# A change to a kernel

A Trainium2 kernel in raw Bass. Each change is traced through the code before it is run; then its result is given, and at the end why.

## The inputs

From the reference program:

~~~python
D_MODEL = 1024
BATCH = 1
SEQ = 512
DEPTH = 2
EPS = 1e-6
ROPE_THETA = 10000.0
NEG = -1e30
TINY = 1e-30
Q_BLOCK = 128
NSA_HEADS = 8
NSA_KV_GROUPS = 2
NSA_HEAD_DIM = 64
CMP_BLOCK = 32
CMP_STRIDE = 16
CMP_HIDDEN = 4 * NSA_HEAD_DIM
SLC_BLOCK = 64
SLC_TOPK = 16
N_LOCAL_FORCED = 2
FORCE_BONUS = 1e4
SLC_Q_BLOCK = 64
WINDOW = 512
MLA_HEADS = 8
MLA_Q_LORA = 256
MLA_KV_LORA = 128
MLA_NOPE = 64
MLA_ROPE = 32
MLA_V = 64
D_FF = 4 * D_MODEL
NSA_Q_COLS = NSA_HEADS * NSA_HEAD_DIM
NSA_KV_COLS = 2 * NSA_KV_GROUPS * NSA_HEAD_DIM
NSA_GATE_COLS = 3 * NSA_HEADS
IN_SPLITS = (NSA_Q_COLS, NSA_KV_COLS, NSA_KV_COLS, NSA_KV_COLS, NSA_GATE_COLS,
             MLA_Q_LORA, MLA_KV_LORA, MLA_ROPE, D_MODEL, D_MODEL)
IN_COLS = sum(IN_SPLITS)
kernel_name = 'hybrid_nsa_mla_gated_block'
_gather_bg = jax.vmap(jax.vmap(lambda t, i: t[i]))
_drawn_inputs = setup_inputs
def setup_inputs(seed: int = 0) -> dict:
    key = jax.random.key(seed)
    ks = jax.random.split(key, 20)
    L = DEPTH
    hd = NSA_HEAD_DIM
    def nrm(k, shape, scale):
        return jax.random.normal(k, shape, jnp.float32) * scale
    def gain(k, shape):
        return 1.0 + nrm(k, shape, 0.02)
    return {
        'x': nrm(ks[0], (BATCH, SEQ, D_MODEL), 1.0),
        'attn_norm': gain(ks[1], (L, D_MODEL)),
        'w_in': nrm(ks[2], (L, D_MODEL, IN_COLS), D_MODEL ** -0.5),
        'cmp_pe': nrm(ks[3], (L, 2, CMP_BLOCK, hd), 0.1),
        'cmp_w1': nrm(ks[4], (L, 2, CMP_BLOCK * hd, CMP_HIDDEN), (CMP_BLOCK * hd) ** -0.5),
        'cmp_w2': nrm(ks[5], (L, 2, CMP_HIDDEN, hd), CMP_HIDDEN ** -0.5),
        'nsa_w_o': nrm(ks[6], (L, NSA_Q_COLS, D_MODEL), NSA_Q_COLS ** -0.5),
        'mla_q_norm': gain(ks[7], (L, MLA_Q_LORA)),
        'mla_kv_norm': gain(ks[8], (L, MLA_KV_LORA)),
        'mla_w_uq': nrm(ks[9], (L, MLA_Q_LORA, MLA_HEADS * (MLA_NOPE + MLA_ROPE)), MLA_Q_LORA ** -0.5),
        'mla_w_ukv': nrm(ks[10], (L, MLA_KV_LORA, MLA_HEADS * (MLA_NOPE + MLA_V)), MLA_KV_LORA ** -0.5),
        'mla_w_o': nrm(ks[11], (L, MLA_HEADS * MLA_V, D_MODEL), (MLA_HEADS * MLA_V) ** -0.5),
        'w_out': nrm(ks[12], (L, D_MODEL, D_MODEL), D_MODEL ** -0.5),
        'mlp_norm': gain(ks[13], (L, D_MODEL)),
        'w_up': nrm(ks[14], (L, D_MODEL, D_FF), D_MODEL ** -0.5),
        'w_down': nrm(ks[15], (L, D_FF, D_MODEL), D_FF ** -0.5),
        'final_norm': gain(ks[16], (D_MODEL,)),
    }
def setup_inputs(seed=0):
    import zlib
    import numpy as np
    out = dict(_drawn_inputs(seed))
    spreads = {}
    factors = {'attn_norm': 8.0,
     'cmp_pe': 2.711,
     'mla_q_norm': 8.0,
     'mla_kv_norm': 8.0,
     'final_norm': 2.846}
    for name, (base, spread) in spreads.items():
        noise = np.random.default_rng([zlib.crc32(name.encode()), seed]).standard_normal(out[name].shape)
        drawn = base * np.exp(spread * noise) if base else spread * noise
        out[name] = jnp.asarray(drawn.astype(out[name].dtype))
    for name, factor in factors.items():
        out[name] = (out[name] * factor).astype(out[name].dtype)
    return out
~~~

## The kernel

This version passes the check below. Parts that the changes do not touch are left out, as marked.

~~~python
from contextlib import ExitStack
import concourse.bass as bass
from concourse import mybir
F32 = mybir.dt.float32
R32 = mybir.dt.float32r
BF16 = mybir.dt.bfloat16
ACT = mybir.ActivationFunctionType
ALU = mybir.AluOpType
AX = mybir.AxisListType
P = 128
L = 2
S = 512
D = 1024
KT = D // P
QT = S // P
HD = 64
HEADS = 8
PAIRS = HEADS // 2
N_CMP = (S - 32) // 16 + 1
NC = 32
EPS = 1e-6
TINY = 1e-30
# ... lines 23 to 31 stand in the diff
UNITS = PREFIX + DURING + LATE
UNIT = {item: u for u, item in enumerate(UNITS)}
U_WB = len(UNITS)
# ... lines 35 to 39 left out
SMALL_UNITS = ("W1", "W2K", "W2V")
SMALL = [u for u, item in enumerate(UNITS) if item[0] in SMALL_UNITS]
BIG = [u for u in range(NU) if u not in SMALL]
SN = {u: n for n, u in enumerate(SMALL)}
# ... lines 44 to 50 stand in the diff
        return SMALL[SN[u] - 2] if SN[u] >= 2 else -1
    return BIG[BN[u] - 2] if BN[u] >= 2 else BN[u] - 2
WUSED0 = 2
NSA_JOBS = [(t, e, br, qt) for t in range(PAIRS) for e in range(2) for br in range(2) for qt in reversed(range(QT))]
MLA_JOBS = [(t, e, 0, qt) for t in range(PAIRS) for e in range(2) for qt in reversed(range(QT))]
JOBS = NSA_JOBS + MLA_JOBS
NJ, NSA_NJ = len(JOBS), len(NSA_JOBS)
NHP = NJ // QT
NHEAD = 2 * HEADS
PT_STEP = 384
PT_LEN = 3 * PT_STEP + S
# ... lines 62 to 71 left out
for item, steps in ((("MLA", 1), (65, 66, 67, 71)), (("MLA", 2), (73, 74, 75, 78)), (("WA", 0), (76, 77, 79, 80)),
                    (("MLA", 3), (81, 82, 83, 86)), (("WA", 1), (84, 85, 87, 88)), (("WA", 2), (90, 91, 93, 94)),
                    (("WA", 3), (96, 97, 98, 99))):
# ... lines 75 to 82 left out
def tile_of(item, piece):
    name, i = item
    if name == "MLA":
        return [("MQ", i, 0), ("MQ", i, 1), ("MK", i, 0), ("MV", i, 0)][piece]
    if name == "WA":
        return ("A", 2 * i + piece // 2)
# ... lines 89 to 97 stand in the diff
G_OUT = len(TILES)
G_MLP = G_OUT + KT
NG = G_MLP + QUARTERS * U_QUARTER
GFREE0 = KT + 4
EMPTY = {}
for i, t in ENDED:
# ... lines 104 to 114 stand in the diff
              default=max([-len(LAST_BANKS)] + [h - NG for h in range(NG) if BANKS[h] == BANKS[g]])) for g in range(NG)]
LAST_T = [max(g for g, t in enumerate(FIRST_TILES) if BANK[t] == 2 + i) for i in range(2)]
ROPED = [("KC", 0), ("KS", 0), ("KW", 0), ("Q", 0), ("Q", 1), ("Q", 2), ("Q", 3)]
PR_ATTN, PR_MLP, PR_QN, PR_KVN, PR_PE, NPAR = 0, 8, 16, 18, 19, 51
QK_AFTER = [NSA_NJ // 2, NSA_NJ, NSA_NJ + 8, NSA_NJ + 16]
V_AFTER = [8, NSA_NJ // QT, NSA_NJ // QT + 2, NSA_NJ // QT + 4]
# ... lines 121 to 147 left out
def build(nc, units, units_n, params, x_in, tables, cf32, cmasks, gates_dram, out):
    ctx = ExitStack()
    with ctx:
        def sb(name, shape, dt):
            return ctx.enter_context(nc.sbuf_tensor(name, shape, dt))
# ... lines 153 to 156 left out
        x = sb("x", [P, KT, S], F32)
        stage = sb("stage", [P, 2, 1024], F32)
        wsplit = sb("wsplit", [P, 2, 2, 1024], R32)
# ... lines 160 to 165 stand in the diff
                pass
        cn = sb("cn", [P, 2, 3, S], R32)
        on = sb("on", [P, 2, 3, S], R32)
        vblk = sb("vblk", [P, 2, 4, P], R32)
        F = sb("F", [P, 8, S], F32)
        E = sb("E", [P, 6, S], F32)
        Y = sb("Y", [P, 2, S], F32)
        rs = sb("rs", [P, S], F32)
        kpe = sb("kpe", [P, S], F32)
        rope = sb("rope", [P, 3, S], F32)
        constf = sb("constf", [P, 2, P], F32)
        constb = sb("constb", [P, 3, P], BF16)
        ones = sb("ones", [P, P], F32)
# ... lines 179 to 190 left out
        VN = area[:, 8192:10240].rearrange("p (t b g n) -> p t b g n", t=QT, b=2, g=2)
        MQ = area[:, 0:4096].rearrange("p (s e c n) -> p s e c n", s=2, e=2, c=2)
        MK = area[:, 4096:8192].rearrange("p (s e c n) -> p s e c n", s=2, e=2, c=2)
        MV = [pcT[:, 0, :, :].rearrange("p c n -> p (c n)").rearrange("p (t e n) -> p t e n", t=QT, e=2),
# ... lines 195 to 200 left out
        HV = area_b[:, 4352:5376].rearrange("p (c j g n) -> p c j g n", c=2, j=2, g=2)
        ident, mask01 = constf[:, 0, :], constf[:, 1, :].rearrange("p (q n) -> p q n", q=QT)
# ... lines 203 to 207 left out
        SB = [bank("S0"), bank("S1")]
# ... lines 209 to 237 left out
        def g_tile(t):
            return PS[BANK[t]]
# ... lines 240 to 277 left out
        s_cosd, s_rot, s_roped = sems("s_cosd", "s_rot", "s_roped")
        s_rhi, s_rlo, s_kl = sems("s_rhi", "s_rlo", "s_kl")
# ... lines 280 to 283 left out
        s_csq, s_cms, s_crms, s_cdiag, s_cspread = sems("s_csq", "s_cms", "s_crms", "s_cdiag", "s_cspread")
# ... lines 285 to 307 left out
        def _(sp):
# ... lines 309 to 341 left out
        def _(pool):
# ... lines 343 to 346 left out
            pool.memset(ones[:, :], 1.0).then_inc(s_init, 1)
            pool.memset(vblk[:, :, :, :].bitcast(F32), 0.0).then_inc(s_init, 1)
            pool.wait_ge(s_const, 48)
            with pool.Fori(0, L) as l:
                def key_rest(br):
                    pool.wait_ge(s_rhi, l * 6 + (br + 1))
                    for gr in range(2):
                        src = F[64 * gr:64 * gr + 64, 4 + (br + 1) % 2, :]
# ... lines 355 to 380 left out
                def mla_key_rest(p):
# ... lines 382 to 384 left out
                    pool.tensor_tensor(MK[64:128, p % 2, :, 1, :], kpe[64:128, :].unsqueeze(1).broadcast_to([64, 2, S]),
                                       MK[64:128, p % 2, :, 0, :], ALU.subtract).then_inc(s_mlo, 1)
# ... lines 387 to 391 left out
                def load_gate(m):
# ... lines 393 to 398 left out
                    pool.dma_start(E[:, 2 + m % 2, :], gates_dram[m]).then_inc(s_ald[m % 2], 16)
# ... lines 400 to 441 left out
        def _(act):
            def split_hi(l, u, f=0):
                split_begins(act, l, u, f)
                act.activation(wslot(u)[:, 0, :], staged(u), ACT.Copy).then_inc(s_whin if u in SN else s_whi, 1)
            def square(n, m, x_ready, gain):
# ... lines 447 to 449 left out
                act.activation(F[:, m % 2, :], x[:, m, :], ACT.Square).then_inc(s_sq, 1)
                act.activation(xg[:, 0, m, :], x[:, m, :], ACT.Copy, scale=gain).then_inc(s_xhi, 1)
            def root(n):
                act.wait_ge(s_ms, n + 1)
                act.activation(rc[:, 1, :], SB[1][:, 0:QT], ACT.Sqrt, scale=1.0 / D, bias=eps).then_inc(s_rms, 1)
            def spread(n):
                act.wait_ge(s_spread, n + 1)
                act.activation(rs[:, :], SB[0][:, :], ACT.Copy).then_inc(s_rs, 1)
# ... lines 458 to 466 left out
            with act.Fori(0, L) as l:
                def emptied(t):
                    act.wait_ge(s_gfree, l * NG + (TILE[t] + 1 + GFREE0))
                def swap(r):
                    act.wait_ge(s_cosd, l * 7 + (r + 1))
                    if r >= 2:
                        act.wait_ge(s_roped, l * 7 + (r - 1))
                    for q in range(4):
                        o = q ^ 1
                        ins = act.activation(F[32 * q:32 * q + 32, r % 2, :], g_tile(ROPED[r])[32 * o:32 * o + 32, :], ACT.Copy)
                    ins.then_inc(s_rot, 1)
                def q_hi(t):
                    act.wait_ge(s_roped, l * 7 + (t + 4))
                    q = F[:, 4 + (t + 3) % 2, :]
                    act.activation(QS[0:64, 2 * t, :], q[0:64], ACT.Copy, scale=NSA_SCALE)
                    act.activation(QS[64:128, 2 * t + 1, :], q[64:128], ACT.Copy, scale=NSA_SCALE).then_inc(s_rhi, 1)
                def k_hi(br):
                    act.wait_ge(s_roped, l * 7 + (2 + br))
# ... lines 485 to 489 left out
                def v_hi():
                    act.wait_ge(s_rs, l * 2 + 1)
                    act.wait_ge(s_wused, l * NU + (UNIT["V", 1] + 1 + WUSED0))
                    for tt in range(QT):
                        src = SB[tt // 2][:, 256 * (tt % 2):256 * (tt % 2) + 256].rearrange("p (a n) -> p a n", n=HD)
                        dst = VN[:, tt, :, :, 0:HD].rearrange("p b g n -> p (b g) n")
                        ins = act.activation(dst, src, ACT.Copy, scale=rc[:, 0, tt:tt + 1])
                    ins.then_inc(s_vhi, 1)
                def copies(kind):
                    if kind == 0:
                        act.wait_ge(s_roped, l * 7 + 1)
                        src = F[:, 4, :]
                    else:
                        emptied(("VC", 0))
                        act.wait_ge(s_tb, l * 2 + 1)
                        src = E[:, 0, :]
# ... lines 506 to 509 left out
                def blocks_hi(kind):
                    act.wait_ge(s_tb, l * 2 + (kind + 1))
                    act.activation(TB[:, kind, :, 0, :], tbf.rearrange("p (j n) -> p j n", j=16), ACT.Copy)\
                        .then_inc(s_tbhi, 1)
                def nsa_gates():
                    act.wait_ge(s_tgT, l + 1)
                    act.activation(gt[:, :, :], g_tile(("GT", 0))[:, 0:QT * 24].rearrange("p (q n) -> p q n", q=QT),
                                   ACT.Tanh, scale=0.5).then_inc(s_tg, 1)
                def swap_key():
                    act.wait_ge(s_pe1, l + 1)
                    act.activation(F[64:96, 6, :], kpe[96:128, :], ACT.Copy)
# ... lines 521 to 528 stand in the diff
                        ins = act.activation(crc[:, 1, kind, :], g_tile(("CM", 0))[:, QT * kind:QT * kind + QT], ACT.Sqrt,
                                             scale=1.0 / (128 if kind else 256), bias=eps)
                    ins.then_inc(s_crms, 1)
                def c_hi(c):
                    act.wait_ge(s_cf, l * 3 + (c + 1))
                    act.activation(cn[:, 0, c, :], E[:, c, :], ACT.Copy).then_inc(s_chi, 1)
                def hidden_copy(kind):
                    act.wait_ge(s_wused, l * NU + (UNIT["W1", 4 * kind + 3] + 1 + WUSED0))
                    act.activation(F[0:64, 6, 256 * kind:256 * kind + 256], O[kind][64:128, 0:256], ACT.Copy)\
# ... lines 538 to 542 left out
                def hidden_hi(kind):
                    act.wait_ge(s_hT, l * 2 + (kind + 1))
                    hT = g_tile(("HT", kind))[:, 0:128]
                    if kind == 0:
                        act.activation(HK[:, 0, :, :].rearrange("p j n -> p (j n)"), hT, ACT.Copy, scale=0.5)\
                            .then_inc(s_hThi, 1)
                    else:
                        dst = HV[:, 0, :, :, :].rearrange("p j g (r n) -> p (j g) r n", n=NC)
                        src = hT.rearrange("p (a n) -> p a n", n=NC).unsqueeze(2).broadcast_to([P, 4, 4, NC])
                        act.activation(dst, src, ACT.Copy, scale=0.5).then_inc(s_hThi, 1)
                def kc_hi():
                    act.wait_ge(s_wused, l * NU + (UNIT["W2K", 0] + 1 + WUSED0))
# ... lines 555 to 565 stand in the diff
                    act.wait_ge(s_cmax, l * 2 + (i + 1))
                    act.activation(F[:, 6 + i, :], F[:, 4 + i, :], ACT.Exp).then_inc(s_cexp, 1)
                def compressed_hi(gr):
                    act.wait_ge(s_cT, l * 2 + (gr + 1))
                    act.activation(pcT[:, gr, 0, :], g_tile(("WT", gr))[:, :], ACT.Copy).then_inc(s_cThi, 1)
                def probs_hi(j):
                    hp, qt = j // QT, JOBS[j][3]
# ... lines 573 to 575 left out
                    act.activation(pt_view(hp % 2, 0, qt), tp_view(j % 2, qt), ACT.Copy).then_inc(s_phi, 1)
# ... lines 577 to 581 left out
                def output_hi(j, n):
                    half_ = slice(64 * (n % 2), 64 * (n % 2) + 64)
                    act.wait_ge(s_pv, l * NHP + (j // QT + 1))
                    if n >= 2:
                        act.wait_ge(s_olo, l * NHEAD + (n - 1))
                    if n == 6:
                        act.wait_ge(s_wused, l * NU + (UNIT["GATE", NGATE - 1] + 1 + WUSED0))
                    act.activation(F[half_, 4 + 2 * (n % 2), :], O[n % 2][64:128, :], ACT.Copy)
                    act.activation(o_place(n, 0), O[n % 2][0:64, :], ACT.Copy).then_inc(s_ohi, 1)
# ... lines 591 to 599 left out
                def mla_q(p, e):
                    emptied(("MQ", p, e))
                    act.activation(MQ[:, p % 2, e, 0, :], E[:, e, :], ACT.Copy).then_inc(s_mhi, 1)
# ... lines 603 to 607 left out
                def mla_v(p):
                    act.wait_ge(s_pv, l * NHP + V_AFTER[p])
                    act.wait_ge(s_wused, l * NU + (UNIT["MLA", p] + 1 + WUSED0))
                    src = g_tile(("MV", p, 0))[:, :].rearrange("p (a n) -> p a n", n=HD)
# ... lines 612 to 616 left out
                for u, item in enumerate(PREFIX):
# ... lines 618 to 622 left out
                    if name == "VC":
                        copies(0)
                    if name == "KS":
                        blocks_hi(0)
                    if item == ("V", 0):
                        k_hi(0)
                        copies(1)
                    if name == "KW":
                        blocks_hi(1)
# ... lines 632 to 668 stand in the diff
                        probs_hi(i - LAG_SPLIT)
                    if i < NJ:
# ... lines 671 to 677 stand in the diff
                            compressed_hi(t[1])
                        if t[0] == "MK":
# ... lines 680 to 682 left out
                    for t in EMPTY_AT[i - 1]:
                        if t[0] == "GATE":
# ... lines 685 to 698 left out
                for m in range(KT):
# ... lines 700 to 702 left out
                    act.activation(H[:, 0, m, :], F[:, 6 + m % 2, :], ACT.Copy, scale=0.5).then_inc(s_mghi, 1)
# ... lines 704 to 706 left out
                def up(f):
                    for m in range(KT):
# ... lines 709 to 713 left out
                        act.activation(H[:, 0, m, :], Y[:, m % 2, :], ACT.Square).then_inc(s_hhi, 1)
# ... lines 715 to 726 left out
        def _(dve):
# ... lines 728 to 743 left out
            def norm_diagonals(n):
# ... lines 745 to 748 left out
                dve.tensor_tensor(F[:, 3, :].rearrange("p (q n) -> p q n", q=QT), ident.unsqueeze(1).broadcast_to([P, QT, P]),
                                  rc[:, 0, :].unsqueeze(2).broadcast_to([P, QT, P]), ALU.mult).then_inc(s_diag, 1)
# ... lines 751 to 760 left out
            with dve.Fori(0, L) as l:
                def evac(tile, unit, dst):
                    dve.wait_ge(s_wused, l * NU + (UNIT[unit] + 1 + WUSED0))
                    dve.tensor_tensor(dst, g_tile(tile)[:, :], rs[:, :], ALU.mult).then_inc(s_gfree, 1)
                def own(item):
                    dve.wait_ge(s_gfree, l * NG + (TILE[item] + 1 + GFREE0))
                def q_lo(t):
                    dve.wait_ge(s_rhi, l * 6 + (t + 3))
                    q = F[:, 4 + (t + 3) % 2, :]
                    rest(QS[64:128, 2 * t, :], q[0:64], NSA_SCALE, QS[0:64, 2 * t, :])
                    rest(QS[0:64, 2 * t + 1, :], q[64:128], NSA_SCALE, QS[64:128, 2 * t + 1, :]).then_inc(s_rlo, 1)
                def cosines(r):
                    dve.wait_ge(s_wused, l * NU + (UNIT[ROPED[r]] + 1 + WUSED0))
                    dve.wait_ge(s_tab, l + 1)
                    if r >= 2:
                        dve.wait_ge(s_roped, l * 7 + (r - 1))
                    dve.tensor_tensor(F[:, 2 + r % 2, :], g_tile(ROPED[r])[:, :], cosR, ALU.mult).then_inc(s_cosd, 1)
                def rotated(r):
# ... lines 779 to 784 left out
                    if r in (5, 6):
                        dve.wait_ge(s_rlo, l * 4 + (r - 4))
                    own(ROPED[r])
                    dve.tensor_tensor(F[:, 4 + r % 2, :], F[:, 2 + r % 2, :], F[:, r % 2, :], ALU.add).then_inc(s_roped, 1)
                def v_lo():
                    dve.wait_ge(s_vhi, l + 1)
                    for tt in range(QT):
                        src = SB[tt // 2][:, 256 * (tt % 2):256 * (tt % 2) + 256].rearrange("p (a n) -> p a n", n=HD)
# ... lines 793 to 813 left out
                def key_products():
                    own(("MISC", 0))
                    dve.tensor_tensor(kpe[64:128, :], E[64:128, 5, :], tabM[64:128, :], ALU.mult).then_inc(s_pe1, 1)
# ... lines 817 to 819 left out
                def nsa_gates():
                    dve.wait_ge(s_tg, l + 1)
                    dve.tensor_scalar(gt[:, :, :], gt[:, :, :], 0.5, 0.5, ALU.mult, ALU.add).then_inc(s_gfree, 1)
                def c_diagonals():
                    dve.wait_ge(s_crms, l + 1)
# ... lines 825 to 834 stand in the diff
                    dve.wait_ge(s_cspread, l * 2 + (c // 2 + 1))
                    gain = par[:, PR_QN + c:PR_QN + c + 1]
                    dve.scalar_tensor_tensor(E[:, c, :], E[:, c, :], gain, g_tile(("CB", c // 2))[:, :],
                                             ALU.mult, ALU.mult).then_inc(s_cf, 1)
                    if c > 0:
                        dve.wait_ge(s_cf, l * 3 + (c + 1))
                        dve.sem_inc(s_gfree, 1)
                def c_lo(c):
                    dve.wait_ge(s_chi, l * 3 + (c + 1))
                    dve.tensor_tensor(cn[:, 1, c, :], E[:, c, :], cn[:, 0, c, :], ALU.subtract).then_inc(s_clo, 1)
                def hidden_sum(kind):
                    cols = slice(256 * kind, 256 * kind + 256)
                    dve.wait_ge(s_hcp, l * 2 + (kind + 1))
                    dve.tensor_tensor(F[0:64, 7, cols], O[kind][0:64, 0:256], F[0:64, 6, cols], ALU.add).then_inc(s_hsum, 1)
                def hidden(kind):
                    cols = slice(256 * kind, 256 * kind + 256)
                    dve.wait_ge(s_ht, l * 2 + (kind + 1))
                    dve.scalar_tensor_tensor(F[0:64, 7, cols], F[0:64, 6, cols], 1.0, F[0:64, 7, cols], ALU.add, ALU.mult)\
                        .then_inc(s_hs, 1)
                def hidden_lo(kind):
                    dve.wait_ge(s_hThi, l * 2 + (kind + 1))
                    hT = g_tile(("HT", kind))[:, 0:128]
                    if kind == 0:
                        ins = rest(HK[:, 1, :, :].rearrange("p j n -> p (j n)"), hT, 0.5,
                                   HK[:, 0, :, :].rearrange("p j n -> p (j n)"))
                    else:
                        hi = HV[:, 0, :, :, :].rearrange("p j g (r n) -> p (j g) r n", n=NC)
                        lo = HV[:, 1, :, :, :].rearrange("p j g (r n) -> p (j g) r n", n=NC)
                        for r in range(4):
                            ins = rest(lo[:, :, r, :], hT.rearrange("p (a n) -> p a n", n=NC), 0.5, hi[:, :, r, :])
                    ins.then_inc(s_gfree, 1)
                def kc_lo():
                    dve.wait_ge(s_kchi, l * 2 + 1)
                    dve.tensor_tensor(kcmp[:, 1, :], g_tile(("W2K", 0))[:, 0:64], kcmp[:, 0, :], ALU.subtract)\
# ... lines 869 to 879 stand in the diff
                    sc = g_tile(("CS", i))[:, :].rearrange("p (a n) -> p a n", n=NC)
                    chain.mark(dve.tensor_reduce(small[:, i, 0:16], sc, AX.X, ALU.max, negate=True))
                    chain.wait()
                    dve.wait_ge(s_kl, l * 2 + 2)
                    ins = dve.tensor_tensor(F[:, 4 + i, :].rearrange("p (a n) -> p a n", n=NC), sc,
                                            small[:, i, 0:16].unsqueeze(2).broadcast_to([P, 16, NC]), ALU.add)
                    ins.then_inc(s_cmax, 1)
                    dve.wait_ge(s_cmax, l * 2 + (i + 1))
                    dve.sem_inc(s_gfree, 1)
                def compressed_weights(i):
# ... lines 890 to 907 left out
                    dve.tensor_tensor(e3, e3, tot.unsqueeze(2).broadcast_to([P, 16, NC]), ALU.mult).then_inc(s_cw, 1)
                def compressed_lo(gr):
                    dve.wait_ge(s_cThi, l * 2 + (gr + 1))
                    dve.tensor_tensor(pcT[:, gr, 1, :], g_tile(("WT", gr))[:, :], pcT[:, gr, 0, :], ALU.subtract)\
# ... lines 912 to 930 left out
                def mla_rotate(p, e):
# ... lines 932 to 934 left out
                    dve.tensor_tensor(E[:, e, :], g_tile(("MQ", p, e))[:, :], tabM, ALU.mult).then_inc(s_gfree, 1)
# ... lines 936 to 957 left out
                def mla_v(p):
                    dve.wait_ge(s_mhi, l * NMHI + (MHI["MV", p, 0] + 1))
                    src = g_tile(("MV", p, 0))[:, :].rearrange("p (a n) -> p a n", n=HD)
                    both = MV[p % 2][:, :, :, :].rearrange("p t e n -> p (t e) n")
                    dve.tensor_tensor(both[:, :, HD:P], src, both[:, :, 0:HD], ALU.subtract).then_inc(s_gfree, 1)
# ... lines 963 to 970 left out
                for u, item in enumerate(PREFIX):
# ... lines 972 to 977 left out
                    if item in ROPED:
                        cosines(ROPED.index(item))
                    if name == "VC":
                        evac(item, item, E[:, 0, :])
                    if name == "CQ":
                        if i == 0:
# ... lines 984 to 1006 stand in the diff
                        evac(item, item, Y[:, i % 2, :])
                    if 0 < u and u in BN and item != ("GATE", FIRST_GATE - 1):
                        split_lo(l, BIG[BN[u] + 2])
                    if name == "VC":
                        blocks(0)
                    if name == "KS":
                        blocks_lo(0)
                    if item == ("V", 0):
                        blocks(1)
                    if name == "KW":
# ... lines 1017 to 1044 stand in the diff
                    if i % 2 == 0 and 0 <= i - LAG_SUM < NJ:
# ... lines 1046 to 1052 stand in the diff
                        if name == "WT":
                            compressed_lo(t[1])
                        if name == "GATE":
# ... lines 1056 to 1095 left out
                def up(f):
                    for m in range(KT):
# ... lines 1098 to 1106 left out
                        dve.tensor_tensor(H[:, 1, m, :], F[:, m % 2, :], H[:, 0, m, :], ALU.subtract).then_inc(s_hlo, 1)
# ... lines 1108 to 1126 left out
        def _(pe):
# ... lines 1128 to 1133 left out
            def rows(t, k):
# ... lines 1135 to 1146 left out
            def spread(n):
                pe.wait_ge(s_diag, n + 1)
                pe.matmul(SB[0][:, :], ones[:, :], F[:, 3, :], start=True, stop=True).then_inc(s_spread, 1)
            pe.sem_inc(s_wused, WUSED0)
            with pe.Fori(0, L) as l:
# ... lines 1152 to 1155 left out
                def emptied(t):
                    pe.wait_ge(s_gfree, l * NG + (TILE[t] + 1 + GFREE0))
                def project(item, first=None):
                    unit(UNIT[item])
                    free(item)
                    tile(g_tile(item)[:, :], UNIT[item], xg, first)
                def values_of(hf):
                    u = UNIT["V", hf]
                    unit(u)
                    for tt in range(QT):
                        dst = SB[tt // 2][:, 256 * (tt % 2):256 * (tt % 2) + 256]
# ... lines 1167 to 1175 left out
                def gates_T():
                    free(("GT", 0))
                    pe.wait_ge(s_pe1, l + 1)
                    pe.sem_inc(s_carry, 1)
                    for tt in range(QT):
                        ins = pe.transpose(g_tile(("GT", 0))[:, 24 * tt:24 * tt + 24], E[0:24, 5, tt * P:(tt + 1) * P],
                                           ident[0:24, 0:24])
                    ins.then_inc(s_tgT, 1)
                def hidden(i):
                    kind, u = i // 4, UNIT["W1", i]
                    if i % 4 == 0:
                        pe.wait_ge(s_tblo, l * 2 + (kind + 1))
                    unit(u)
                    for c in range(4):
                        j = 4 * (i % 4) + c
                        for b in range(2):
                            ins = pe.matmul(O[kind][:, 0:256], TB[:, kind, j, :, :].rearrange("p c n -> p (c n)"), wtile(u, c, 256)(b),
                                            start=j == 0 and b == 0, stop=j == 15 and b == 1)
                    ins.then_inc(s_wused, 1)
                def hidden_T(kind):
                    free(("HT", kind))
                    pe.wait_ge(s_hs, l * 2 + (kind + 1))
                    pe.sem_inc(s_carry, 1)
                    for c in range(2):
                        ins = pe.transpose(g_tile(("HT", kind))[:, 64 * c:64 * c + 64],
                                           F[0:64, 7, 256 * kind + P * c:256 * kind + P * c + P], ident[0:64, 0:64])
                    ins.then_inc(s_hT, 1)
# ... lines 1203 to 1207 left out
                        ins = three(g_tile(("W2K", 0))[:, 0:64], wtile(UNIT["W2K", 0], c), lambda b: HK[:, b, c, :],
                                    c == 0, c == 1)
# ... lines 1210 to 1216 left out
                            ins = three(g_tile(("W2V", 0))[:, 64 * gr:64 * gr + 64], lambda b: HV[:, b, c, gr, :],
                                        wtile(UNIT["W2V", 0], c, 64), c == 0, c == 1)
                    ins.then_inc(s_wused, 1)
                def compressed_scores(i, piece):
                    dst, q2 = g_tile(("CS", i)), piece // 4
                    qt = 2 * i + q2
                    if piece == 0:
                        free(("CS", i))
                        emptied(("W2K", 0))
                        pe.wait_ge(s_rlo, l * 4 + 4)
                    for h in (2 * (piece % 4), 2 * (piece % 4) + 1):
                        for c in range(2):
                            pe.matmul(dst[:, q2 * 256 + h * NC:q2 * 256 + (h + 1) * NC],
                                      QS[:, h, qt * P:(qt + 1) * P], kcmp[:, c, (h // 4) * NC:(h // 4 + 1) * NC],
                                      start=(piece == 0 and h == 0 and c == 0), stop=False, skip_group_check=True)
                    if piece % 4 == 3:
                        ins = pe.matmul(dst[:, q2 * 256:(q2 + 1) * 256], identb,
                                        cmask[:, qt, :].unsqueeze(1).broadcast_to([P, HEADS, NC]),
                                        start=False, stop=(q2 == 1), skip_group_check=True)
                    if piece == 7:
                        ins.then_inc(s_cs, 1)
                def weights_T(gr):
                    free(("WT", gr))
                    pe.wait_ge(s_cw, l * 2 + 2)
                    for qt in range(QT):
                        cols = (qt % 2) * 256 + gr * P
                        ins = pe.transpose(g_tile(("WT", gr))[:, qt * P:(qt + 1) * P], F[:, 6 + qt // 2, cols:cols + P],
                                           ident)
                    ins.then_inc(s_cT, 1)
                def c_mean_squares():
                    free(("CM", 0))
                    pe.wait_ge(s_csq, l * 3 + 3)
                    for kind, tiles in enumerate(((0, 1), (2,))):
# ... lines 1250 to 1262 stand in the diff
                    if piece == 0:
                        unit(u)
                        free(("GATE", i))
                    for k in (2 * piece, 2 * piece + 1):
                        ins = three(dst, wtile(u, k), rows(xg, k), k == 0, k == KT - 1)
                    if piece == PIECES - 1:
                        ins.then_inc(s_wused, 1)
                def mla(p, piece):
# ... lines 1271 to 1275 left out
                    dst = g_tile(tile_of(("MLA", p), piece))
                    if piece < 2:
                        for k in range(2):
                            ins = three(dst[:, :], wtile(u, 2 * k + piece), rows(cn, k), k == 0, k == 1)
                        ins.then_inc(s_mready, 1)
                    elif piece == 2:
                        three(dst[:, :], wtile(u, 4), rows(cn, 2), True, True).then_inc(s_mready, 1)
                    else:
                        for tt in range(QT):
                            ins = three(dst[:, tt * P:(tt + 1) * P], lambda c: cn[:, c, 2, tt * P:(tt + 1) * P],
# ... lines 1286 to 1292 stand in the diff
                        pe.wait_ge(s_rs, l * 2 + 1)
                        values_of(i)
                    elif name == "W1":
                        hidden(i)
# ... lines 1297 to 1303 stand in the diff
                        project(item, lambda k: pe.wait_ge(s_xlo, l * 16 + (k + 1)))
                        pe.wait_ge(s_init, 4)
                        pe.wait_ge(s_const, 48)
                        mean_square(l * 2)
                    elif name == "VC":
# ... lines 1309 to 1323 stand in the diff
                    dst = SB[i % 2]
                    if i >= 2:
                        pe.wait_ge(s_exp, l * NJ + (i - 1))
                    if i < NSA_NJ:
                        for c in range(2):
                            pe.matmul(dst[:, 0:w], QS[:, 2 * t + e, qt * P:w], KN[:, br, t // 2, c, 0:w],
                                      start=(c == 0), stop=False)
                    else:
                        if qt == QT - 1:
# ... lines 1333 to 1336 left out
                    pe.matmul(dst[:, qt * P:w], identb, causal, start=False, stop=True).then_inc(s_scores, 1)
                def turn(j):
# ... lines 1339 to 1343 left out
                    for kt in range(JOBS[j][3] + 1):
                        ins = pe.transpose(TP[j % 2][:, kt * P:(kt + 1) * P], F[:, j % FR, kt * P:(kt + 1) * P], ident)
                    ins.then_inc(s_trans, 1)
                def values(j):
                    t, e, br, kt = JOBS[j]
                    nsa, slot = j < NSA_NJ, (j // QT) % 2
                    n = (0 if nsa else HEADS) + 2 * t + e
# ... lines 1351 to 1356 stand in the diff
                        emptied(("MV", t, 0))
                    if nsa and br == 1 and kt == 0:
                        gr, b = t // 2, 2 * (t % 2) + e
                        emptied(("WT", gr))
                        for c in range(2):
                            pe.matmul(dst[:, :], vblk[:, gr, b, :], pcT[:, gr, c, :], start=False, stop=False,
                                      skip_group_check=True)
                    v = VN[:, kt, br, t // 2, :] if nsa else MV[t % 2][:, kt, e, :]
                    for c in range(2):
                        ins = pe.matmul(dst[:, kt * P:S], v, PT[:, slot, c, kt * S:(kt + 1) * S - kt * P],
# ... lines 1367 to 1394 left out
                pe.wait_ge(s_rlo, l * 4 + 4)
                for i in range(STEPS):
                    if i < NJ:
                        scores(i)
                    if 0 <= i - LAG_PV < NJ:
# ... lines 1400 to 1406 stand in the diff
                pe.wait_ge(s_olo, l * NHEAD + NHEAD)
                for m in range(KT):
# ... lines 1409 to 1413 left out
                    for k in range(4):
                        ins = three(b_tile(m)[:, :], wtile(u, 4 * (m % 2) + k), rows(xg, 4 + k), k == 0, k == 3)
# ... lines 1416 to 1452 left out
def _units(w):
# ... lines 1454 to 1457 left out
    for l in range(L):
        wi, w1, w2 = w["w_in"][l], w["cmp_w1"][l], w["cmp_w2"][l]
        def put(u, slab):
            dst = narrow[l * NS + SN[u]] if u in SN else slabs[l * NB + BN[u]]
# ... lines 1462 to 1477 left out
        for kind in range(2):
# ... lines 1479 to 1504 left out
        for kind in range(2):
# ... lines 1506 to 1539 left out
    ins = {k: nc.dram_tensor(k, v.shape, mb.dt.from_np(v.dtype), kind="ExternalInput").ap() for k, v in arrays.items()}
# ... lines 1541 to 1545 left out
~~~

## The check

Each version is built for the chip and then run in the instruction-level simulator with its race detector on. The run must end, and the outputs must be finite and agree with the reference within bounds. A version can fail by a data race, a semaphore race, a deadlock, NaN or inf, wrong values, a read of memory that it has not written, or a refusal by the build. The simulator fills memory that was never written with NaN and refuses most reads of bytes that still belong to an earlier tile.

## Change 1, to the kernel above

~~~diff
--- before.py
+++ after.py
@@ -23,9 +23,9 @@
 NSA_SCALE = HD ** -0.5
 MLA_SCALE = 96 ** -0.5
 NGATE = 2 * KT
-PREFIX = [("KC", 0), ("VC", 0), ("KS", 0), ("V", 0), ("KW", 0), ("V", 1), ("Q", 0), ("MISC", 0), ("W1", 0), ("Q", 1),
-          ("W1", 1), ("CQ", 0), ("Q", 2), ("W1", 2), ("CQ", 1), ("W1", 3), ("Q", 3), ("CQ", 2), ("W1", 4), ("GATE", 0),
-          ("W2K", 0), ("GATE", 1), ("W1", 5), ("GATE", 2), ("W1", 6), ("GATE", 3), ("W1", 7), ("GATE", 4), ("W2V", 0)]
+PREFIX = [("KC", 0), ("VC", 0), ("KS", 0), ("V", 0), ("KW", 0), ("V", 1), ("Q", 0), ("CQ", 0), ("Q", 1), ("CQ", 1),
+          ("W1", 0), ("CQ", 2), ("W1", 1), ("Q", 2), ("W1", 2), ("MISC", 0), ("W1", 3), ("Q", 3), ("W1", 4), ("GATE", 0),
+          ("W1", 5), ("GATE", 1), ("W2K", 0), ("GATE", 2), ("W1", 6), ("GATE", 3), ("W1", 7), ("GATE", 4), ("W2V", 0)]
 FIRST_GATE, EARLY = 5, 12
 DURING = [("GATE", i) for i in range(FIRST_GATE, EARLY)] + [("MLA", 0)] + [("GATE", i) for i in range(EARLY, NGATE)]
 LATE = [("MLA", 1), ("MLA", 2), ("WA", 0), ("MLA", 3), ("WA", 1), ("WA", 2), ("WA", 3)]
@@ -44,7 +44,7 @@
 BN = {u: b for b, u in enumerate(BIG)}
 NS, NB = len(SMALL), len(BIG)
 BN.update({NU + b: NB + b for b in range(2)})
-SMALL_AT = {("Q", 0): [0], ("MISC", 0): [1], ("CQ", 0): [2], ("Q", 2): [3], ("CQ", 1): [4], ("Q", 3): [5], ("GATE", 0): [6],
+SMALL_AT = {("Q", 1): [0], ("CQ", 1): [1], ("CQ", 2): [2], ("Q", 2): [3], ("MISC", 0): [4], ("Q", 3): [5], ("GATE", 0): [6],
             ("GATE", 1): [7], ("GATE", 2): [8], ("GATE", 3): [9]}
 def earlier(u):
     if u in SN:
@@ -89,9 +89,9 @@
     return item
 def ends(item, piece):
     return not (item[0] == "GATE" and piece < PIECES - 1 or item[0] == "WA" and piece % 2 == 0)
-FIRST_TILES = [("KC", 0), ("VC", 0), ("KS", 0), ("KW", 0), ("Q", 0), ("MISC", 0), ("Q", 1), ("GT", 0), ("CQ", 0), ("Q", 2),
-               ("CQ", 1), ("Q", 3), ("HT", 0), ("CQ", 2), ("W2K", 0), ("GATE", 0), ("CM", 0), ("GATE", 1), ("CB", 0),
-               ("CB", 1), ("CS", 0), ("GATE", 2), ("CS", 1), ("GATE", 3), ("GATE", 4), ("HT", 1), ("W2V", 0)]
+FIRST_TILES = [("KC", 0), ("VC", 0), ("KS", 0), ("KW", 0), ("Q", 0), ("CQ", 0), ("Q", 1), ("CQ", 1), ("CQ", 2), ("CM", 0),
+               ("Q", 2), ("MISC", 0), ("CB", 0), ("CB", 1), ("GT", 0), ("Q", 3), ("HT", 0), ("GATE", 0), ("GATE", 1),
+               ("W2K", 0), ("GATE", 2), ("CS", 0), ("GATE", 3), ("CS", 1), ("GATE", 4), ("HT", 1), ("W2V", 0)]
 ENDED = [(i, tile_of(*piece)) for i in range(STEPS) for piece in FILL[i] if ends(*piece)]
 TILES = FIRST_TILES + [t for _, t in ENDED]
 TILE = {t: g for g, t in enumerate(TILES)}
@@ -104,11 +104,11 @@
     EMPTY[t] = max([i + 1] + list(EMPTY.values()))
 EMPTY_AT = {i: [t for t in EMPTY if EMPTY[t] == i] for i in range(-2, STEPS + 1)}
 BANK = {t: g % 4 for g, t in enumerate(FIRST_TILES)}
+for t in (("HT", 1), ("W2V", 0), ("WT", 0), ("WT", 1)):
+    BANK[t] = 5
 shared = [t for _, t in ENDED if t[0] != "WT"]
 for n, t in enumerate(shared):
-    BANK[t] = 0 if n < 3 else n % 2
-for _, t in ENDED:
-    BANK.setdefault(t, 1)
+    BANK[t] = (n + 1 + BANK["GATE", FIRST_GATE - 1]) % 2
 LAST_BANKS = [0, 1, 4, 5]
 BANKS = [BANK[t] for t in TILES] + [LAST_BANKS[n % 4] for n in range(NG - G_OUT)]
 BEFORE = [max([h for h in range(g) if BANKS[h] == BANKS[g]],
@@ -160,6 +160,8 @@
         xg = sb("xg", [P, 2, KT, S], R32)
         area = sb("area", [P, AREA], R32)
         area_b = sb("area_b", [P, 2 * 2 * PT_LEN], R32)
+        with nc.sbuf_tensor("csq", [P, 3, S], F32) as csq:
+            pass
         pcT = sb("pcT", [P, 2, 2, S], R32)
         with nc.sbuf_tensor("narrow", [P, 2, 2, 1024], R32) as narrow:
             with nc.sbuf_tensor("stage_n", [P, 2, 1024], F32) as stage_n:
@@ -521,8 +523,7 @@
                     act.activation(F[96:128, 6, :], kpe[64:96, :], ACT.Copy).then_inc(s_swap, 1)
                 def c_square(c):
                     emptied(("CQ", c))
-                    act.wait_ge(s_roped, l * 7 + 7)
-                    act.activation(F[:, c, :], E[:, c, :], ACT.Square).then_inc(s_csq, 1)
+                    act.activation(csq[:, c, :], E[:, c, :], ACT.Square).then_inc(s_csq, 1)
                 def c_root():
                     act.wait_ge(s_cms, l + 1)
                     for kind in range(2):
@@ -555,11 +556,10 @@
                     act.activation(kcmp[:, 0, :], g_tile(("W2K", 0))[:, 0:64], ACT.Copy).then_inc(s_kchi, 1)
                 def vc_hi():
                     act.wait_ge(s_wused, l * NU + (UNIT["W2V", 0] + 1 + WUSED0))
-                    for gr in range(2):
-                        for b in range(4):
-                            rows = slice(32 * b, 32 * b + 32)
-                            ins = act.activation(vblk[rows, gr, b, 0:HD], g_tile(("W2V", 0))[rows, 64 * gr:64 * gr + 64],
-                                                 ACT.Copy)
+                    for b in range(4):
+                        rows = slice(32 * b, 32 * b + 32)
+                        src = g_tile(("W2V", 0))[rows, 0:2 * HD].rearrange("p (g n) -> p g n", g=2)
+                        ins = act.activation(vblk[rows, :, b, 0:HD], src, ACT.Copy)
                     ins.then_inc(s_kchi, 1)
                 def compressed_exp(i):
                     act.wait_ge(s_kpe, l + 1)
@@ -632,37 +632,35 @@
                     if item == ("V", 1):
                         v_hi()
                         k_hi(1)
+                    if item == ("CQ", 0):
+                        q_hi(0)
+                    if item == ("CQ", 1):
+                        q_hi(1)
+                    if name == "CQ":
+                        c_square(i)
+                    if item == ("Q", 2):
+                        c_root()
                     if name == "MISC":
-                        q_hi(0)
+                        q_hi(2)
                         swap_key()
-                    if item == ("CQ", 0):
+                    if item == ("Q", 3):
                         nsa_gates()
-                        q_hi(1)
-                    if item == ("CQ", 1):
-                        q_hi(2)
-                    if item == ("W1", 3):
                         hidden_copy(0)
                         hidden_tanh(0)
-                    if item == ("CQ", 2):
+                    if item in ROPED:
+                        swap(ROPED.index(item))
+                    if item == ("GATE", 0):
+                        q_hi(3)
                         hidden_hi(0)
-                        q_hi(3)
-                        for c in range(2):
-                            c_square(c)
-                    if item == ("GATE", 0):
-                        c_square(2)
+                    if item == ("GATE", 2):
                         kc_hi()
-                    if item == ("GATE", 1):
-                        c_root()
-                    if item == ("GATE", 4):
+                    if item == ("W1", 7):
                         hidden_copy(1)
                         hidden_tanh(1)
-                    if item in ROPED:
-                        swap(ROPED.index(item))
                     if name == "GATE":
                         gate_tanh(i)
                     for n in SMALL_AT.get(item, []):
                         split_hi(l, SMALL[n])
-                hidden_hi(1)
                 act.wait_ge(s_cspread, l * 2 + 2)
                 for i in range(STEPS):
                     if 0 <= i - LAG_SPLIT < NJ:
@@ -671,7 +669,9 @@
                         exps(i)
                     if i < 2:
                         compressed_exp(i)
-                    if i == 2:
+                    if i == 1:
+                        hidden_hi(1)
+                    if i == 3:
                         vc_hi()
                     for t in EMPTY_AT[i]:
                         if t[0] == "WT":
@@ -825,10 +825,9 @@
                     chain.mark(dve.reciprocal(crc[:, 0, :, :], crc[:, 1, :, :]))
                     chain.wait()
                     dve.sem_inc(s_gfree, 1)
-                    dve.wait_ge(s_rlo, l * 4 + 3)
                     for kind in range(2):
-                        dst = F[:, 3 + 2 * kind, :].rearrange("p (q n) -> p q n", q=QT)
-                        ins = dve.tensor_tensor(dst, ident.unsqueeze(1).broadcast_to([P, QT, P]),
+                        ins = dve.tensor_tensor(csq[:, kind, :].rearrange("p (q n) -> p q n", q=QT),
+                                                ident.unsqueeze(1).broadcast_to([P, QT, P]),
                                                 crc[:, 0, kind, :].unsqueeze(2).broadcast_to([P, QT, P]), ALU.mult)
                     ins.then_inc(s_cdiag, 1)
                 def c_norm(c):
@@ -869,11 +868,10 @@
                         .then_inc(s_gfree, 1)
                 def vc_lo():
                     dve.wait_ge(s_kchi, l * 2 + 2)
-                    for gr in range(2):
-                        for b in range(4):
-                            rows = slice(32 * b, 32 * b + 32)
-                            ins = dve.tensor_tensor(vblk[rows, gr, b, HD:P], g_tile(("W2V", 0))[rows, 64 * gr:64 * gr + 64],
-                                                    vblk[rows, gr, b, 0:HD], ALU.subtract)
+                    for b in range(4):
+                        rows = slice(32 * b, 32 * b + 32)
+                        src = g_tile(("W2V", 0))[rows, 0:2 * HD].rearrange("p (g n) -> p g n", g=2)
+                        ins = dve.tensor_tensor(vblk[rows, :, b, HD:P], src, vblk[rows, :, b, 0:HD], ALU.subtract)
                     ins.then_inc(s_gfree, 1)
                 def compressed_max(i):
                     dve.wait_ge(s_cs, l * 2 + (i + 1))
@@ -984,23 +982,14 @@
                             dve.wait_ge(s_cc, l * 2 + 2)
                         if i == 1:
                             dve.wait_ge(s_tb, l * 2 + 2)
-                    if item == ("CQ", 0):
-                        nsa_gates()
-                    if item == ("CQ", 2):
-                        hidden_lo(0)
-                    if name == "CQ":
                         evac(item, item, E[:, i, :])
                     if name == "MISC":
                         evac(item, item, E[:, 5, :])
                         key_products()
-                    if item == ("GATE", 1):
-                        c_diagonals()
+                    if item == ("GATE", 0):
+                        hidden_lo(0)
                     if item == ("GATE", 2):
-                        for c in range(3):
-                            c_norm(c)
-                        compressed_max(0)
-                    if item == ("GATE", 3):
-                        compressed_max(1)
+                        kc_lo()
                     if name == "GATE":
                         if i >= 2:
                             dve.wait_ge(s_gst[i % 2], l * (16 * KT) + 16 * (i // 2))
@@ -1017,28 +1006,32 @@
                         blocks_lo(1)
                     if item == ("V", 1):
                         v_lo()
+                    if item == ("CQ", 0):
+                        q_lo(0)
+                    if item == ("CQ", 1):
+                        q_lo(1)
+                    if item == ("W1", 2):
+                        c_diagonals()
                     if name == "MISC":
-                        q_lo(0)
+                        q_lo(2)
                         key_sum()
-                    if item == ("CQ", 0):
-                        q_lo(1)
-                    if item == ("CQ", 1):
-                        q_lo(2)
-                    if item == ("W1", 3):
+                        for c in range(3):
+                            c_norm(c)
+                    if item == ("Q", 3):
+                        nsa_gates()
                         hidden_sum(0)
                         hidden(0)
-                    if item == ("CQ", 2):
-                        q_lo(3)
-                    if item == ("GATE", 0):
-                        kc_lo()
                     if item in ROPED:
                         rotated(ROPED.index(item))
+                    if item == ("GATE", 0):
+                        q_lo(3)
+                    if item == ("W1", 7):
+                        hidden_sum(1)
+                        hidden(1)
+                    if item in (("GATE", 3), ("GATE", 4)):
+                        compressed_max(i - 3)
                     for n in SMALL_AT.get(item, []):
                         split_lo(l, SMALL[n])
-                    if item == ("GATE", 4):
-                        hidden_sum(1)
-                        hidden(1)
-                hidden_lo(1)
                 for i in range(STEPS):
                     if i < NJ:
                         max_of(i)
@@ -1046,7 +1039,9 @@
                         sums_of(i - LAG_SUM)
                     if 0 <= i - LAG_SPLIT < NJ:
                         probs_lo(i - LAG_SPLIT)
-                    if i == 2:
+                    if i == 1:
+                        hidden_lo(1)
+                    if i == 3:
                         vc_lo()
                     for t in EMPTY_AT[i]:
                         name = t[0]
@@ -1250,13 +1245,13 @@
                         for tt in range(QT):
                             for c in tiles:
                                 ins = pe.matmul(g_tile(("CM", 0))[:, QT * kind + tt:QT * kind + tt + 1],
-                                                F[:, c, tt * P:(tt + 1) * P], ones[:, 0:1], start=c == tiles[0],
+                                                csq[:, c, tt * P:(tt + 1) * P], ones[:, 0:1], start=c == tiles[0],
                                                 stop=c == tiles[-1])
                     ins.then_inc(s_cms, 1)
                 def c_spread(kind):
                     free(("CB", kind))
                     pe.wait_ge(s_cdiag, l + 1)
-                    pe.matmul(g_tile(("CB", kind))[:, :], ones[:, :], F[:, 3 + 2 * kind, :], start=True, stop=True)\
+                    pe.matmul(g_tile(("CB", kind))[:, :], ones[:, :], csq[:, kind, :], start=True, stop=True)\
                         .then_inc(s_cspread, 1)
                 def gate(i, piece):
                     u, dst = UNIT["GATE", i], g_tile(("GATE", i))[:, :]
@@ -1286,7 +1281,7 @@
                                         wtile(u, 5), True, True)
                         ins.then_inc(s_wused, 1)
                 def gate_ahead(i):
-                    project(("GATE", i), (lambda k: compressed_scores(i - 2, k)) if i in (2, 3) else None)
+                    project(("GATE", i), (lambda k: compressed_scores(i - 3, k)) if i in (3, 4) else None)
                 for item in PREFIX:
                     name, i = item
                     if name == "V":
@@ -1297,7 +1292,7 @@
                     elif name == "W2K":
                         compressed_keys()
                     elif name == "W2V":
-                        hidden_T(1)
+                        continue
                     elif name == "GATE":
                         gate_ahead(i)
                     elif name == "KC":
@@ -1309,15 +1304,15 @@
                         project(item, lambda k: spread(l * 2) if k == 5 else None)
                     else:
                         project(item)
-                    if item == ("W1", 1):
-                        gates_T()
-                    if item == ("Q", 3):
-                        hidden_T(0)
-                    if item == ("GATE", 0):
+                    if item == ("Q", 2):
                         c_mean_squares()
-                    if item == ("GATE", 1):
+                    if item == ("MISC", 0):
                         c_spread(0)
                         c_spread(1)
+                    if item == ("W1", 3):
+                        gates_T()
+                    if item == ("GATE", 0):
+                        hidden_T(0)
                 def scores(i):
                     t, e, br, qt = JOBS[i]
                     w = (qt + 1) * P
@@ -1351,6 +1346,8 @@
                     dst = O[n % 2]
                     opens = kt == QT - 1 and br == 0
                     pe.wait_ge(s_plo, l * NJ + (j + 1))
+                    if opens and n == 1:
+                        emptied(("WT", 1))
                     if opens and n >= 2:
                         pe.wait_ge(s_ofree, l * NHEAD + (n - 1))
                     if opens and not nsa and e == 0:
@@ -1400,7 +1397,9 @@
                         values(i - LAG_PV)
                     if 0 <= i - LAG_T < NJ:
                         turn(i - LAG_T)
-                    if i == 1:
+                    if i == 0:
+                        hidden_T(1)
+                    if i == 2:
                         compressed_values()
                     for piece in FILL[i]:
                         between(*piece)
~~~

### Trace

1. The diff, in order.
- PREFIX: new unit order (CQ tiles early, MISC after W1 2, W2K after GATE 1).
- SMALL_AT: narrow-weight splits move to other items.
- FIRST_TILES: new numbering, which sets TILE, BANK, BEFORE and every s_gfree target.
- BANK: HT 1, W2V, WT 0 and WT 1 go to bank 5; shared tiles alternate over 0 and 1.
- Allocation: `csq` [P,3,S] F32 is opened and closed before pcT.
- c_square, c_diagonals, c_mean_squares, c_spread: F is replaced by csq, and waits on s_roped and s_rlo go.
- vc_hi, vc_lo: eight instructions become four, with both groups in one operand.
- ACT and DVE prefix schedules: q_hi, q_lo, c_root, c_diagonals, c_norm, nsa_gates, hidden_*, kc_* and compressed_max move.
- Steps: hidden_hi(1) and hidden_lo(1) at i == 1, vc_* at i == 3.
- PE: compressed scores inside GATE 3 and 4, W2V skipped in the prefix, hidden_T(1) at i == 0, compressed_values at i == 2, and a wait on WT 1 before O[1] opens.

2. Tile numbers. FIRST_TILES now gives KC 0, VC 1, KS 2, KW 3, Q0 4, CQ0 5, Q1 6, CQ1 7, CQ2 8, CM 9, Q2 10, MISC 11, CB0 12, CB1 13, GT 14, Q3 15, HT0 16, GATE0 17, GATE1 18, W2K 19, GATE2 20, CS0 21, GATE3 22, CS1 23, GATE4 24, HT1 25, W2V 26. Banks are g % 4, except HT1 and W2V at 5. s_gfree is one counter, and `own(item)` and `emptied(t)` both wait for l * NG + TILE + 1 + GFREE0. The order of increments on Vector therefore matters wherever such a wait stands.

3. csq storage. It is 3 × 512 × 4 = 6144 bytes per partition, and pcT is 8192. csq is closed before pcT is allocated, so pcT can take its bytes and there is no growth. Does csq meet live pcT data? ACT writes csq after `emptied(("CQ", c))`; PE reads it after `s_csq, l * 3 + 3`; Vector overwrites parts 0 and 1 after s_crms, which follows s_cms, so PE has finished reading. PE's c_spread reads after s_cdiag. The first pcT write, compressed_hi, waits on s_cT, an increment by PE transposes issued after c_spread. The Trainium skill on TensorE states that matmuls start and complete in program order, which carries c_spread along. The previous layer's MV reads are also PE matmuls ahead of the CQ projection that ACT's wait depends on. The alias closes.

4. F rows. The old waits in c_square and c_diagonals protected F[:, 0..2], F[:, 3] and F[:, 5]. Those rows are no longer touched there, so the removed waits have nothing left to guard.

5. vc_hi. `g_tile(("W2V", 0))[rows, 0:2 * HD]` viewed as (g n) has shape 32 × 2 × 64. `vblk[rows, :, b, 0:HD]` has the same shape. Dim 0 carries the partitions and the later dims step inside the row. The start quadrants are those of the old code. This closes.

6. Bank 5. HT 1 goes where O[1] held the W1 sums if PS[5] is O[1]; the bank assignment lines are left out. hidden_T(1) waits `s_hs, l * 2 + 2`, which follows hidden_sum(1), and that waits on hidden_copy(1) through s_hcp. Both readers of O[1] are done by then. The value job with n == 1 waits `emptied(("WT", 1))` before opening. No fault is shown here.

7. Vector's s_gfree increments, trip by trip, above the layer base l * NG + GFREE0. Does each own() find its count? Increments come from evac, from the rotation of each ROPED tile, and from the named helpers.
- KC: 1; own needs 0 + 1 = 1.
- VC: 2. KS: 3, needs 3. KW: 4, needs 4. V has no entry in FIRST_TILES.
- Q0: 5, needs 5.
- CQ0: 6, by evac. Q1: 7, needs 7. CQ1: 8.
- W1 0: none in prefix code for it. CQ2: 9. W1 1: none.
- Q2: its own release makes 10, but `own(ROPED[r])` with r = 5 needs TILE 10 + 1 = 11.

8. Who could supply the eleventh? Tile 9 is CM. Its increment is `dve.sem_inc(s_gfree, 1)` inside c_diagonals, called on Vector under `if item == ("W1", 2)`. PREFIX has ("Q", 2) and then ("W1", 2), so that call comes after `rotated(5)` in the same instruction stream. A Vector wait cannot be passed by a later Vector increment.

9. Could the base carry one spare count? The lines that seed s_gfree are left out. The old order gives a test: Q2 was TILE 9 and the releases before it were KC, VC, KS, KW, Q0, MISC, Q1, GT and CQ0, nine, so its own made 10, exactly the target. Old Q3 was TILE 11, with Q2 and CQ1 added, so its own made 12, again exact. `own(("MISC", 0))` must hold key_products back until the evac into E[:, 5, :] has landed, so a spare count would leave that read unguarded. The base is exact.

10. Could the rotation's release be issued by another engine, ahead of time? Its statement lies in the omitted lines of rotated. It does not matter: only eleven tiles have numbers up to 10, Q2's release is one of them, and CM's is Vector's own later instruction. MISC is released later still.

11. Is CM released later for every placement? c_mean_squares follows Q2 on PE, c_root stands at Q2 on ACT, and c_diagonals waits on s_crms. None of them gives a gfree count without Vector reaching W1 2. The stall forms at l = 0, on the first pass.

12. Later counts, had Q2 passed: CM 11, MISC 12 against own 12, CB0 and CB1 make 14, GT 15, Q3 16 against own 16. These agree, so only the Q2/CM pair blocks.

13. Another swap: GATE3's evac precedes compressed_max(0), while CS0 is 21 and GATE3 22. No printed own() names either. The old list had a like swap, W2K 14 and GATE0 15, with the gate evacuated first. It is a weaker hazard and lies after the stall.

14. Consequence of the stall. Vector stops before the final add of Q2, so s_roped stays at l * 7 + 5. ACT's `q_hi(2)` needs l * 7 + 6 and blocks. PE later waits on `s_cdiag`, which Vector's `c_diagonals` must raise, and blocks as well.

15. Weighing. The csq alias, the vblk views and the bank 5 moves close on the printed waits. The release order does not: Vector at ("Q", 2) waits for 11 releases when only 10 can exist, and the eleventh is behind it in its own stream. This holds on every schedule and comes first. The forecast is a deadlock in the first layer's prefix.

Verdict before the run: it deadlocks (chance of passing: 4 in 100).

### Result

The version deadlocked.

~~~text
DeadlockException: Deadlock detected!
simulate(): machine quiescent with 14 timeline(s) still parked — deadlock:
  Core 0: DVE waits for an instruction of its own.
  The program has branches, so an instruction said to be still to come may never run.
  Core 0: DVE is stuck at I-3881 (TensorTensor, kernel.py:788): s_gfree (Sem119) is 22 and must be >= 23. DVE I-3690 (TensorTensor, kernel.py:780) adds 1 on each pass of its loop, and DVE is stuck in that loop at I-3881; 103 more instructions would add to it.
  Core 0: SP is stuck at I-10122 (FusedRegOps, just before kernel.py:314): s_wlon1 (Sem114) is 1 and must be >= 2. DVE I-3846 (TensorTensor, kernel.py:731) adds 1 on each pass of its loop, and DVE is stuck in that loop at I-3881; 4 more instructions would add to it.
  Core 0: PE is stuck at I-6257 (Mat
~~~

## Trying a fix

Steps 7 and 8 found it: DVE needs `s_gfree` >= 23 (`GFREE0` 12, plus 11), holds 22, and `c_diagonals` follows. Numbering Q 2 before CM follows PE and Vector order. The CS/GATE mismatch of step 13 is mended by calling `compressed_max` before the gate's `evac`.

~~~diff
--- before.py
+++ after.py
@@ -90,6 +90,6 @@
 def ends(item, piece):
     return not (item[0] == "GATE" and piece < PIECES - 1 or item[0] == "WA" and piece % 2 == 0)
-FIRST_TILES = [("KC", 0), ("VC", 0), ("KS", 0), ("KW", 0), ("Q", 0), ("CQ", 0), ("Q", 1), ("CQ", 1), ("CQ", 2), ("CM", 0),
-               ("Q", 2), ("MISC", 0), ("CB", 0), ("CB", 1), ("GT", 0), ("Q", 3), ("HT", 0), ("GATE", 0), ("GATE", 1),
+FIRST_TILES = [("KC", 0), ("VC", 0), ("KS", 0), ("KW", 0), ("Q", 0), ("CQ", 0), ("Q", 1), ("CQ", 1), ("CQ", 2), ("Q", 2),
+               ("CM", 0), ("MISC", 0), ("CB", 0), ("CB", 1), ("GT", 0), ("Q", 3), ("HT", 0), ("GATE", 0), ("GATE", 1),
                ("W2K", 0), ("GATE", 2), ("CS", 0), ("GATE", 3), ("CS", 1), ("GATE", 4), ("HT", 1), ("W2V", 0)]
 ENDED = [(i, tile_of(*piece)) for i in range(STEPS) for piece in FILL[i] if ends(*piece)]
@@ -991,4 +991,6 @@
                     if item == ("GATE", 2):
                         kc_lo()
+                    if item in (("GATE", 3), ("GATE", 4)):
+                        compressed_max(i - 3)
                     if name == "GATE":
                         if i >= 2:
@@ -1029,6 +1031,4 @@
                         hidden_sum(1)
                         hidden(1)
-                    if item in (("GATE", 3), ("GATE", 4)):
-                        compressed_max(i - 3)
                     for n in SMALL_AT.get(item, []):
                         split_lo(l, SMALL[n])
~~~

Q 2 is now tile 9, so its own release makes 10 and meets its wait; CM makes 11, MISC 12. Q 2 and CM exchange banks 1 and 2, whose earlier users CQ 0 and Q 1 are released before PE needs them. The scores PE issues inside a gate do not depend on that gate's `evac`. The remaining risk is a second fault in steps 0 to 3, where `FILL` is left out. Chance of passing: 76 in 100.

The patched version passed the check.

The pass confirms that renumbering Q 2 ahead of CM lets the prefix finish; the patched version was not run on a chip. It cures the deadlock and keeps the change. Moving `compressed_max` ahead of the evac of GATE 3 and GATE 4 makes the release order match the list, but its need is not proven.

## Why change 1 failed

The deciding rule comes from the code: where an `own()` on Vector counts releases that only Vector makes, its target must be no higher than the number of releases that Vector has issued by then, and no lower than the number up to and including the tile's own. A target above the number issued can never be met, and one below the number up to the tile's own release lets the wait pass before that release. The order of the earlier releases among themselves does not change these counts. Before the change no CM release stood ahead of Q2 in the list, and Q2's own release met its target. A chip would hang too: the Trainium skill's page on debugging hangs lists an unsatisfiable set of semaphore waits as a cause.

The trace in hindsight. Steps 7 and 8 decided it, and both hold. Step 9 had to argue the base from the old order because the seeding lines are left out; the message settles it, since 22 = 12 + 10. The release inside rotated was also unseen; the message places a DVE TensorTensor that adds 1 to s_gfree at line 780, among the left-out lines of rotated. Step 13's CS0 and GATE3 order is changed in the patched version, so its pass says nothing on whether that hazard was real. Step 12's later counts fit the pass. Steps 3 and 6 lean partly on left-out lines.

To carry over. When a reorder renumbers tiles that share one counting semaphore, list the releases in the releasing engine's program order and compare each same-engine wait's target with the count reached by then, the tile's own release included.
